# A change to a kernel

A Trainium2 kernel in raw Bass. Each change is traced through the code before it is run; then its result is given, and at the end why.

## The inputs

From the reference program:

~~~python
D_MODEL = 1024
BATCH = 1
SEQ = 512
DEPTH = 2
DEC_BATCH = 1
DEC_SEQ = 32
PAST_LEN = 128
CHUNK = 64
N_EVEN = (DEPTH + 1) // 2
N_ODD = DEPTH // 2
ALPHA = (2 * DEPTH) ** 0.25
BETA = (8 * DEPTH) ** -0.25
LN_EPS = 1e-5
D_MIX = D_MODEL
GLA_HEADS = 4
GLA_DV = D_MIX // 2 // GLA_HEADS
GLA_DK = GLA_DV // 2
GLA_GATE_RANK = 16
GLA_GATE_TAU = 16.0
POOL_GROUPS = 4
POOL_WIDTH = D_MIX // 2
POOL_CH = POOL_WIDTH // POOL_GROUPS
POOL_WINDOWS = (2, 4, 8, 16)
POOL_HIST = 15
D_IN_EVEN = 2 * GLA_HEADS * GLA_DK + 2 * GLA_HEADS * GLA_DV + GLA_GATE_RANK + POOL_WIDTH
MLA_HEADS = 8
MLA_NOPE = 64
MLA_ROPE = 32
MLA_V = 64
MLA_Q_RANK = 256
MLA_KV_RANK = 128
ROPE_THETA = 10000.0
ATTN_Q_BLOCK = 128
MLA_SCALE = (MLA_NOPE + MLA_ROPE) ** -0.5
GMLP_GROUPS = 4
GMLP_WIDTH = D_MIX - MLA_HEADS * MLA_V
GMLP_CH = GMLP_WIDTH // GMLP_GROUPS
GMLP_CHUNK = 128
D_IN_ODD = MLA_Q_RANK + MLA_KV_RANK + MLA_ROPE + 2 * GMLP_WIDTH
N_GROUPS = 4
EXPERTS_PER_GROUP = 8
TOP_K = 2
~~~

The reference program's inputs, by name, type and shape:

~~~text
x_prompt: float32 [1, 512, 1024]
x_sample: float32 [1, 32, 1024]
state_gla: float32 [1, 1, 4, 64, 128]
state_pool: float32 [1, 1, 15, 512]
cache_mla_ckv: float32 [1, 1, 128, 128]
cache_mla_kpe: float32 [1, 1, 128, 32]
w_in_even: float32 [1, 1024, 2064]
w_gate_up: float32 [1, 16, 256]
b_gate: float32 [1, 256]
gla_norm_g: float32 [1, 128]
pool_w: float32 [1, 4, 128, 128]
pool_scale: float32 [1, 512]
w_out_even: float32 [1, 1024, 1024]
w_in_odd: float32 [1, 1024, 1440]
mla_q_norm_g: float32 [1, 256]
mla_w_uq: float32 [1, 256, 768]
mla_kv_norm_g: float32 [1, 128]
mla_w_uk: float32 [1, 128, 512]
mla_w_uv: float32 [1, 128, 512]
gmlp_norm_g: float32 [1, 512]
gmlp_norm_b: float32 [1, 512]
gmlp_ws: float32 [1, 4, 128, 128]
gmlp_bs: float32 [1, 4, 128]
w_out_odd: float32 [1, 1024, 1024]
ln_mix_g: float32 [2, 1024]
ln_mix_b: float32 [2, 1024]
router_group_w: float32 [2, 1024, 4]
router_group_b: float32 [2, 4]
router_expert_w: float32 [2, 1024, 32]
router_expert_b: float32 [2, 32]
expert_w1: float32 [2, 32, 1024, 256]
expert_w3: float32 [2, 32, 1024, 256]
expert_w2: float32 [2, 32, 256, 1024]
ln_ffn_g: float32 [2, 1024]
ln_ffn_b: float32 [2, 1024]
~~~

## The kernel

This version passes the check below. Parts that the changes do not touch are left out, as marked.

~~~python
import concourse.bass as bass
from concourse import mybir
from contextlib import ExitStack
import numpy as np
F32 = mybir.dt.float32
I32 = mybir.dt.int32
U32 = mybir.dt.uint32
ALU = mybir.AluOpType
ACT = mybir.ActivationFunctionType
AX = mybir.AxisListType
P = 128
DM = 1024
KT = DM // P
SEQ, DEC, PAST = 512, 32, 128
TOK = SEQ + DEC
ROWS = [128, 128, 128, 128, 32]
NT = len(ROWS)
DEPTH = 2
ALPHA = float((2 * DEPTH) ** 0.25)
EPS = 1e-5
NE, DE = 32, 256
NG, EPG = 4, 8
SLOTS = 64
# ... lines 24 to 30 stand in the diff
HALF = DM // 2
MH, MN, MR, MV = 8, 64, 32, 64
QW, QR = MN + MR, 256
AW, MW = QR + P + MR, 512
SCALE = float((MN + MR) ** -0.5)
GH, GK, GV, GR = 4, 64, 128, 16
def put(table, name, array):
    a = np.zeros((P, array.shape[1]), np.float32)
    a[:array.shape[0]] = array
    table[name] = a
def constant_table():
    c = {}
    i = np.arange(P)
    put(c, "ident", np.eye(P))
    put(c, "tri_strict", (i[:, None] < i[None, :]) * 1.0)
    put(c, "tri_incl", (i[:, None] <= i[None, :]) * 1.0)
    put(c, "ones", np.ones((P, P)))
    put(c, "iota", np.tile(np.arange(P)[None, :], (P, 1)))
    tok = np.arange(NT)[None, :] * P + i[:, None]
    valid = tok < TOK
    put(c, "valid", valid * 1.0)
# ... lines 52 to 58 stand in the diff
    for w in (2, 4, 8, 16):
        inside = (i[:, None] <= i[None, :]) & (i[:, None] > i[None, :] - w)
        count = np.minimum(i[None, :] + 1, w)
        put(c, f"first{w}", inside / count - np.eye(P))
        put(c, f"window{w}", inside / w - np.eye(P))
        before = (i[:, None] - P) > (i[None, :] - w)
        put(c, f"before{w}", before / w)
        put(c, f"history{w}", ((np.arange(15)[:, None] - 15) > (np.arange(DEC)[None, :] - w)) / w)
    put(c, "causal", ((i[:, None] <= i[None, :]) & (chunk[:, None] == chunk[None, :])) * 1.0)
    inv = (10000.0 ** (-np.arange(16, dtype=np.float32) * 2.0 / 32)).astype(np.float32)
    pos = np.concatenate([np.arange(SEQ), PAST + np.arange(DEC)])
    pos = np.concatenate([pos, np.zeros(NT * P - TOK)]).astype(np.float32)
    ang = (pos[:, None] * inv[None, :]).astype(np.float32).reshape(NT, P, 16).transpose(1, 0, 2)
# ... lines 72 to 78 stand in the diff
    at, places = 0, {}
    for g in ("all", "route", "even", "rope"):
        first = at
        for name in groups[g]:
            places[name] = (at - first, c[name].shape[1])
            at += c[name].shape[1]
        places["group " + g] = (first, at - first)
    return np.ascontiguousarray(np.concatenate(list(c.values()), 1).astype(np.float32)), places
class Constants:
    def __init__(self, nc, ctx, S, group, name):
        first, width = S.places["group " + group]
        self.places, self.tile = S.places, ctx.enter_context(nc.sbuf_tensor(name, [P, width], F32))
        self.source = S.d["constants"][:, first:first + width]
    def __call__(self, name):
        at, width = self.places[name]
        return self.tile[:, at:at + width]
class Stage(ExitStack):
# ... lines 96 to 98 left out
    def sb(self, name, shape, dt=F32):
        return self.enter_context(self.nc.sbuf_tensor(self.prefix + name, shape, dt))
# ... lines 101 to 103 left out
    def __exit__(self, *exc):
        out = super().__exit__(*exc)
        if exc[0] is None and self.sems:
# ... lines 107 to 116 left out
class Norm:
    def __init__(self, nc, sb, sem, name, ring=2, by_act=False):
# ... lines 119 to 126 left out
        self.var, self.root, self.centred, self.scaled, self.done = (sem(name + s) for s in ("_var", "_root", "_centred", "_scaled", "_done"))
        self.chain = Chain(sem(name + "_dve"))
    def link(self, dve, ins):
        dve.wait_ge(self.chain.sem, self.chain.inc(ins))
    def vector(self, dve, t, n, src, dst):
# ... lines 132 to 135 left out
        if t == NT - 1:
            dve.wait_ge(self.done, t)
            self.finish(dve, t, n, src, dst)
    def statistics(self, dve, t, n, src):
        V, i = self.nc.vector, t % self.ring
# ... lines 141 to 146 left out
        self.link(dve, V.tensor_scalar(self.ve[0:n, i:i + 1], self.mv[0:n, i, 1:2], EPS, None, ALU.add))
        V.reciprocal(self.ve[0:n, i:i + 1], self.ve[0:n, i:i + 1]).then_inc(self.var, 1)
    def centre(self, dve, t, n, src):
        V, i = self.nc.vector, t % self.ring
        V.scalar_tensor_tensor(src[0:n, :], src[0:n, :], self.mv[0:n, i, 0:1], self.g[0:n, :], ALU.subtract, ALU.mult).then_inc(self.centred, 1)
    def finish(self, dve, t, n, src, dst):
        V, i = self.nc.vector, t % self.ring
        dve.wait_ge(self.root, t + 1)
        dve.wait_ge(self.centred, 1 if self.by_act else t + 1)
        V.scalar_tensor_tensor(dst[0:n, :], src[0:n, :], self.rstd[0:n, i:i + 1], self.b[0:n, :], ALU.mult, ALU.add).then_inc(self.done, 1)
# ... lines 157 to 165 left out
    def pool(self, pool, t, n, src, dst):
        G, i = self.nc.gpsimd, t % self.ring
        if t < NT - 1:
            if self.by_act:
# ... lines 170 to 172 left out
                G.tensor_tensor(dst[0:n, :], src[0:n, :], self.b[0:n, :], ALU.add).then_inc(self.done, 1)
# ... lines 174 to 178 left out
            G.tensor_tensor(dst[0:n, :], src[0:n, :], self.b[0:n, :], ALU.add).then_inc(self.done, 1)
class Weights(Stage):
    W13, W2 = KT * 2 * DE, 2 * DM
    def __init__(self, nc, S, layer):
        super().__init__(nc, f"w{layer}_")
        self.S, self.layer, self.more = S, layer, None
        self.in13 = [self.sem(f"in13_{j}") for j in range(NBUF)]
        self.in2 = [self.sem(f"in2_{j}") for j in range(NBUF)]
    def place(self, m):
        return m % NBUF
    def turn(self, m):
        return m // NBUF + 1
    def at(self, j):
        size = self.W13 + self.W2
        return self.S.shared[:, j * size:(j + 1) * size] if j < 2 else self.more[:, (j - 2) * size:(j - 1) * size]
    def w13(self, j):
        return self.at(j)[:, 0:self.W13].rearrange("p (i h k n) -> p i h k n", i=2, h=2, k=4)
    def w2(self, j):
        return self.at(j)[:, self.W13:].rearrange("p (f n) -> p f n", f=2)
    def load13(self, sp, e, j):
        for i, name in enumerate(("expert_w1", "expert_w3")):
            sp.dma_start(self.w13(j)[:, i, :, :, :], self.S.d[name][self.layer, bass.ds(e, 1), :, :].rearrange("e (h p k) n -> p (e h) k n", h=2, k=4)).then_inc(self.in13[j], 16)
    def load2(self, sp, e, j):
        sp.dma_start(self.w2(j), self.S.d["expert_w2"][self.layer, bass.ds(e, 1), :, :].rearrange("e (p f) n -> p (e f) n", f=2)).then_inc(self.in2[j], 16)
    def load_first(self, sp, places):
        for m in places:
            self.load13(sp, m, m)
            self.load2(sp, m, m)
class Logits:
    FIRST = 2 * (Weights.W13 + Weights.W2)
    def __init__(self, nc, S, W, order, banks):
        self.nc, self.S, self.W, self.order, self.banks = nc, S, W, order, banks
# ... lines 211 to 213 left out
        self.loaded, self.turned, self.copied, self.ready = (W.sem("logits_" + x) for x in ("loaded", "turned", "copied", "ready"))
    def load(self, sp):
        layer = self.W.layer
        sp.dma_start(self.wr[:, :, 0:NG], self.S.d["router_group_w"][layer].rearrange("(k p) n -> p k n", p=P)).then_inc(self.loaded, 16)
        sp.dma_start(self.wr[:, :, NG:], self.S.d["router_expert_w"][layer].rearrange("(k p) n -> p k n", p=P)).then_inc(self.loaded, 16)
    def turn(self, pe, i):
        t = self.order[i]
        n = ROWS[t]
        for h in range(2):
            m = 2 * i + h
            if m >= 4:
                pe.wait_ge(self.copied, m - 3)
            for q in range(4):
                k = 4 * h + q
                mm = self.nc.tensor.transpose(self.S.bank[self.banks[m % 4]][:, q * P:q * P + n], self.S.x_tok[0:n, t, k * P:(k + 1) * P], self.S.ident("ident")[0:n, 0:n])
            mm.then_inc(self.turned, 1)
# ... lines 230 to 238 left out
    def place(self, i, n):
        return self.S.bank[7 if i < NT - 1 else 6][0:n, i * 36:(i + 1) * 36]
    def product(self, pe, i):
# ... lines 242 to 245 left out
        for k in range(KT):
            mm = self.nc.tensor.matmul(self.place(i, n), self.ring[:, i % 2, k, 0:n], self.wr[:, k, :], start=(k == 0), stop=(k == KT - 1))
        mm.then_inc(self.ready, 1)
def out_products(T, lower, upper, t, catT, wo, rows):
    n = ROWS[t]
    if t < 4:
        for h, bank in enumerate((lower, upper)):
# ... lines 253 to 259 left out
def residual(V, lower, upper, t, x_tok, s):
    n = ROWS[t]
    parts = [(lower[0:n, :], HALF), (upper[0:n, :], HALF)] if t < 4 else [(lower[DEC * q:DEC * (q + 1), 0:256], 256) for q in range(4)]
    for i, (y, width) in enumerate(parts):
        cols = slice(i * width, (i + 1) * width)
        ins = V.scalar_tensor_tensor(s[0:n, cols], x_tok[0:n, t, cols], ALPHA, y, ALU.mult, ALU.add)
    return ins
ROOT_SEED = 519526879.0
def inverse_root(V, link, y, h, t, mean_square):
    link(V.tensor_scalar(h, mean_square, EPS, -0.5, ALU.add, ALU.mult))
    link(V.tensor_scalar(y.bitcast(I32), h.bitcast(I32), -0.5, ROOT_SEED, ALU.mult, ALU.add))
# ... lines 271 to 274 left out
class RowNorm:
    def __init__(self, nc, sb, sem, name, ring):
# ... lines 277 to 279 left out
        self.half, self.tmp = sb(name + "_half", [P, ring]), sb(name + "_tmp", [P, ring])
        self.done = sem(name + "_done")
        self.chain = Chain(sem(name + "_dve"))
    def link(self, dve, ins):
        dve.wait_ge(self.chain.sem, self.chain.inc(ins))
    def statistics(self, dve, i, n, src):
        V, r = self.nc.vector, i % self.ring
# ... lines 287 to 291 left out
    def finish(self, dve, i, n, src, dst):
        V, r = self.nc.vector, i % self.ring
        self.link(dve, V.scalar_tensor_tensor(src[0:n, :], src[0:n, :], self.mv[0:n, r, 0:1], self.g[0:n, :], ALU.subtract, ALU.mult))
        V.scalar_tensor_tensor(dst[0:n, :], src[0:n, :], self.rstd[0:n, r:r + 1], self.b[0:n, :], ALU.mult, ALU.add).then_inc(self.done, 1)
# ... lines 296 to 306 left out
def even_mixer(nc, S, W):
    bank, x_tok, ident = S.bank, S.x_tok, S.ident("ident")
# ... lines 309 to 316 left out
    OUT_BANKS = [(2, 3), (0, 1), (2, 3), (0, 1), (2, 3)]
    R = W.logits = Logits(nc, S, W, ORDERS[0], [0, 1, 4, 5])
    with Stage(nc, "m0_") as ctx:
        sb, sem = ctx.sb, ctx.sem
        C = Constants(nc, ctx, S, "even", "m0_const")
# ... lines 322 to 367 left out
        D = S.d
        @block.sync
        def _(sp):
            sp.dma_start(S.ident.tile[:], S.ident.source).then_inc(c_in, 16)
# ... lines 372 to 387 left out
            for j, t in enumerate(ORDER):
                sp.wait_ge(ln.done, j + 1)
# ... lines 390 to 393 left out
        def _(act):
# ... lines 395 to 399 left out
            act.dma_start(C.tile[:], C.source).then_inc(small, 16)
# ... lines 401 to 487 left out
        def _(dve):
            V = nc.vector
            def link(ins):
                dve.wait_ge(dch.sem, dch.inc(ins))
# ... lines 492 to 503 left out
            def output(j):
                t = ORDER[j]
                n = ROWS[t]
                lower, upper = (bank[i] for i in OUT_BANKS[j])
# ... lines 508 to 574 left out
        def _(pe):
# ... lines 576 to 613 left out
            def out_pool(j):
                lower, upper = (bank[i] for i in OUT_BANKS[j])
# ... lines 616 to 622 left out
            def out_heads(j):
                lower, upper = (bank[i] for i in OUT_BANKS[j])
                pe.wait_ge(a_c, j + 1)
                out_half(T, lower, upper, ORDER[j], cat(j), wo, range(0, 4)).then_inc(p_y, 1)
            def between(j, i):
# ... lines 628 to 733 left out
            for i in range(NT):
                if i < NT - 1:
                    pe.wait_ge(ln.done, PLACE[R.order[i]] + 1)
# ... lines 737 to 739 left out
def odd_mixer(nc, S, W):
    bank, x_tok, ident, D = S.bank, S.x_tok, S.ident("ident"), S.d
    KEYS = SEQ + PAST + DEC
    FIRST, FW = [0, AW, AW + MW], [AW, MW, MW]
    KPOS = [0, 128, 256, 384, SEQ + PAST]
    with Stage(nc, "m1_") as ctx:
        sb = ctx.sb
# ... lines 747 to 750 left out
        with Stage(nc, "m1w_") as wc, ExitStack() as inner:
            w = [S.shared[:, KT * FIRST[c]:KT * (FIRST[c] + FW[c])].rearrange("p (k n) -> p k n", k=KT) for c in range(3)]
            at = KT * (FIRST[2] + FW[2])
# ... lines 754 to 762 left out
            C = Constants(nc, pc, S, "rope", "m1_const")
# ... lines 764 to 812 left out
            def _(act):
# ... lines 814 to 817 left out
                act.dma_start(C.tile[:], C.source).then_inc(ws_in, 16)
# ... lines 819 to 884 left out
                for i in range(8):
                    pair, part = i // 2, i % 2
# ... lines 887 to 890 left out
                    A.activation(kT[0:MN, 2 * pair + 1, keys], bank[i % 4][MN:P, 0:width], ACT.Copy).then_inc(a_k, 1)
            @block.vector
            def _(dve):
                V = nc.vector
                def link(ins):
                    dve.wait_ge(dch.sem, dch.inc(ins))
# ... lines 897 to 905 left out
                def rotated_keys(slot, rows):
                    at = KPOS[slot] if slot < NT else SEQ
# ... lines 908 to 927 left out
                for t, n in enumerate(ROWS):
# ... lines 929 to 936 left out
                    at = QR + P
# ... lines 938 to 959 left out
            def _(pool):
# ... lines 961 to 965 left out
                for t, n in enumerate(ROWS):
# ... lines 967 to 969 left out
                    G.tensor_tensor(gv[0:n, i, :], gv[0:n, i, :], vb[0:n, :], ALU.add).then_inc(g_vn, 1)
                pool.wait_ge(g_vn, NT)
            @block.tensor
            def _(pe):
# ... lines 974 to 991 left out
                def small_transposes(slot, rows, latents):
# ... lines 993 to 996 left out
                    T.transpose(bank[3][0:QW, 384:384 + rows], kst[0:rows, slot, :], ident[0:rows, 0:rows]).then_inc(p_small, 1)
# ... lines 998 to 1043 left out
                for i in range(8):
                    pair, part = i // 2, i % 2
# ... lines 1046 to 1052 left out
                    T.matmul(bank[i % 4][:, 0:keys.stop - keys.start], wuk[:, pair * P:(pair + 1) * P], ckvT[:, keys], start=True, stop=True).then_inc(p_k, 1)
                pe.wait_ge(a_qT, NT)
                for i, (at, rows) in enumerate([(0, P), (128, P), (256, P), (384, P), (SEQ, PAST), (SEQ + PAST, DEC)]):
                    if i >= 4:
                        pe.wait_ge(d_val, NT + 2 + i - 3)
                    T.matmul(bank[4 + i % 4][0:rows, :], ckvT[:, at:at + rows], wuv[:], start=True, stop=True).then_inc(p_val, 1)
        with Stage(nc, "m1a_") as ac:
# ... lines 1060 to 1077 left out
            KB = [[(k, k * P, P) for k in range(t + 1)] for t in range(4)] + [[(4, SEQ, PAST), (5, SEQ + PAST, DEC)]]
# ... lines 1079 to 1082 left out
            def _(sp):
# ... lines 1084 to 1088 left out
                for t, n in enumerate(ROWS):
                    sp.wait_ge(ln.done, t + 1)
                    sp.dma_start(S.x_rows.rearrange("(t h) c -> t (h c)", h=2)[t * P:t * P + n, :], x_tok[0:n, t, :]).then_inc(S.x_stored, 16)
            @block.tensor
            def _(pe):
                T = nc.tensor
                def scores(i):
                    t, h = items[i]
                    n, first = ROWS[t], KB[t][0][1]
                    if i >= 3:
                        pe.wait_ge(a_p, i - 2)
                    T.matmul(bank[i % 3][0:n, 0:WIDTH[t]], qT[:, h, t * P:t * P + n], kT[:, h, first:first + WIDTH[t]], start=True, stop=True).then_inc(p_s, 1)
                def turn(i):
                    t, h = items[i]
                    n = ROWS[t]
                    pe.wait_ge(a_p, i + 1)
                    if i >= 2:
                        pe.wait_ge(d_pT, i - 1)
                    for b, (_, at, rows) in enumerate(KB[t]):
                        mm = T.transpose(bank[3 + i % 2][0:rows, b * P:b * P + n], pr[0:n, i % 3, b * P:b * P + rows], ident[0:n, 0:n])
                    mm.then_inc(p_pT, 1)
# ... lines 1110 to 1119 left out
                def turn_u(t, into):
                    n = ROWS[t]
                    for k in range(4):
                        mm = T.transpose(bank[into][:, k * P:k * P + n], u[0:n, t, k * P:(k + 1) * P], ident[0:n, 0:n])
                    mm.then_inc(p_u, 1)
                def turn_att(t, into):
                    n = ROWS[t]
                    pe.wait_ge(d_att, t + 1)
                    for k in range(4):
                        mm = T.transpose(bank[into][:, k * P:k * P + n], att[0:n, 2 * k:2 * k + 2, :].rearrange("p h d -> p (h d)"), ident[0:n, 0:n])
# ... lines 1130 to 1142 left out
                for i, (t, h) in enumerate(items):
                    if i + 2 < N_ITEMS:
                        scores(i + 2)
                    turn(i)
# ... lines 1147 to 1167 left out
                LAST = NT - 1
                pe.wait_ge(a_p, N_ITEMS)
                turn_u(LAST, 0)
# ... lines 1171 to 1173 left out
                turn_att(LAST, 1)
# ... lines 1175 to 1178 left out
                for i in range(NT):
                    if i < NT - 1:
                        pe.wait_ge(ln.done, i + 1)
                        R.turn(pe, i)
# ... lines 1183 to 1215 left out
            def _(dve):
                V = nc.vector
                def link(ins):
                    dve.wait_ge(dch.sem, dch.inc(ins))
                def maximum(i):
# ... lines 1221 to 1227 left out
                    link(V.reduce_max(mx[0:n, j:j + 1], bank[j][0:n, 0:WIDTH[t]], AX.X))
# ... lines 1229 to 1249 left out
                def output(t):
                    lower, upper = (bank[6], bank[7]) if t < 4 else (bank[2], None)
                    dve.wait_ge(p_y, t + 1)
                    link(residual(V, lower, upper, t, x_tok, x_tok[:, t, :]))
# ... lines 1254 to 1268 left out
                        ln.statistics(dve, t - 2, ROWS[t - 2], x_tok[:, t - 2, :])
                    if h == 2 and t >= 2:
                        if t == 2:
                            dve.wait_ge(ln_in, 32)
                        normed(t - 2)
                normalise(NT - 1)
                ln.statistics(dve, NT - 2, P, x_tok[:, NT - 2, :])
                normed(NT - 2)
                output(NT - 1)
                ln.statistics(dve, NT - 1, DEC, x_tok[:, NT - 1, :])
                normed(NT - 1)
            @block.gpsimd
            def _(pool):
                pool.wait_ge(ln.done, NT)
# ... lines 1283 to 1294 stand in the diff
        gcur = sb("e_gcur", [P, 2], I32)
        with Stage(nc, L) as rc:
            rb, rs = rc.sb, rc.sem
            C = Constants(nc, rc, S, "route", L + "const")
            R = W.logits
            SAMPLE, FINAL = R.order.index(4), NT - 1
            bias = rb("r_b", [P, NG + NE])
            lg = rb("r_lg", [P, NT, NG + NE])
            g8 = rb("r_g8", [P, NT, 8])
            gm = rb("r_gm", [P, NT, 8])
            gi = rb("r_gi", [P, NT, 8], U32)
            gsel = rb("r_gsel", [P, NT])
            pen = rb("r_pen", [P, NT, NG])
            em = rb("r_em", [P, NT, NE])
# ... lines 1309 to 1320 left out
            ranki, fl, po = (rb("r_" + x, [P, 2 * NT], I32) for x in ("ranki", "fl", "po"))
            psel = rb("r_psel", [P, 2 * NT])
            free = S.shared[:, R.FIRST:]
            widths = [2 * NT * SLOTS, 2 * NT * MAXB, 2 * NT * MAXB]
# ... lines 1325 to 1330 left out
            cmpb = rb("r_cmpb", [NE, OVER])
            base = rb("r_base", [P, NE])
            row = rb("r_row", [1, 64])
            tmp1 = rb("r_tmp1", [1, 64])
            nb1 = rb("r_nb1", [1, 1])
            tok2 = rb("r_tok2", [P, MAXB], I32)
# ... lines 1337 to 1343 left out
            def _(sp):
                sp.dma_start(bias[:, 0:NG], S.d["router_group_b"][layer:layer + 1, :].to_broadcast([P, NG])).then_inc(w_in, 16)
                sp.dma_start(bias[:, NG:], S.d["router_expert_b"][layer:layer + 1, :].to_broadcast([P, NE])).then_inc(w_in, 16)
                sp.dma_start(C.tile[:], C.source).then_inc(w_in, 16)
                W.load_first(sp, range(2, NBUF))
# ... lines 1349 to 1354 left out
            def _(pe):
                T = nc.tensor
                R.turn(pe, FINAL)
# ... lines 1358 to 1360 left out
                for i in range(FINAL):
                    T.matmul(bank[1][0:NE, 0:1], A[:, i, :], C("ones")[:, 0:1], start=(i == 0), stop=False)
                T.matmul(bank[0][:, 0:FINAL * NE], C("tri_strict"), A[:, 0:FINAL, :].rearrange("p t e -> p (t e)"), start=True, stop=False, skip_group_check=True)
                for i in range(FINAL):
                    T.matmul(bank[0][:, (i + 1) * NE:NT * NE].rearrange("p (t e) -> p t e", e=NE), C("ones"),
                             A[:, i:i + 1, :].to_broadcast([P, NT - 1 - i, NE]), start=False, stop=False, skip_group_check=True)
                pe.wait_ge(d_top, 2)
                T.matmul(bank[1][0:NE, 0:1], A[:, FINAL, :], C("ones")[:, 0:1], start=False, stop=True).then_inc(p_count, 1)
                T.matmul(bank[0][:, FINAL * NE:NT * NE], C("tri_strict"), A[:, FINAL, :], start=False, stop=True, skip_group_check=True).then_inc(p_count, 1)
                pe.wait_ge(d_blocks, 1)
                T.matmul(bank[2][:, 0:NE], nblkb[:], C("tri_strict")[0:NE, 0:NE], start=True, stop=True).then_inc(p_base, 1)
                T.matmul(bank[3][0:NE, 0:1], C("tri_incl")[0:NE, 0:NE], nblk[:], start=True, stop=True).then_inc(p_base, 1)
                for half in range(2):
                    pe.wait_ge(d_place, half + 1)
                    for i in range(NT * half, NT * (half + 1)):
                        mm = T.matmul(bank[5][0:SLOTS, 0:MAXB], ohp[:, i, :], val[:, i, :], start=(i == 0), stop=(i == 2 * NT - 1))
                mm.then_inc(p_place, 1)
                pe.wait_ge(d_over, 1)
                T.matmul(bank[4][0:1, 0:OVER], C("ones")[0:NE, 0:1], cmpb[:], start=True, stop=True).then_inc(p_over, 1)
# ... lines 1380 to 1387 left out
            def _(dve):
                V = nc.vector
                def link(ins):
                    dve.wait_ge(dch.sem, dch.inc(ins))
# ... lines 1392 to 1394 left out
                def choose(first, last):
                    s, c = slice(first, last), last - first
                    dve.wait_ge(R.ready, last)
                    if first <= SAMPLE < last:
                        ins = V.tensor_tensor(lg[0:DEC, SAMPLE, :], R.place(SAMPLE, DEC), bias[0:DEC, :], ALU.add)
                    full = [i for i in range(first, last) if i != SAMPLE]
                    if full:
                        a, b = full[0], full[-1] + 1
                        ins = V.tensor_tensor(lg[:, a:b, :], bank[7 if b < NT else 6][:, a * 36:b * 36].rearrange("p (t n) -> p t n", n=36),
                                              bias[:].unsqueeze(1).to_broadcast([P, b - a, 36]), ALU.add)
                    link(ins)
                    link(V.tensor_copy(g8[:, s, 0:NG], lg[:, s, 0:NG]))
                    for i in range(first, last):
                        ins = V.max(gm[:, i, :], g8[:, i, :])
                    link(ins)
                    for i in range(first, last):
# ... lines 1411 to 1413 left out
                    link(V.tensor_tensor(pen[:, s, :], C("iota")[:, 0:NG].unsqueeze(1).to_broadcast([P, c, NG]),
                                         gsel[:, s].unsqueeze(2).to_broadcast([P, c, NG]), ALU.not_equal))
                    for i in range(first, last):
                        ins = V.scalar_tensor_tensor(em[:, i, :].rearrange("p (g e) -> p g e", g=NG), pen[:, i, :].unsqueeze(2).to_broadcast([P, NG, EPG]),
                                                     -BIG, lg[:, i, NG:].rearrange("p (g e) -> p g e", g=NG), ALU.mult, ALU.add)
                    link(ins)
                    for i in range(first, last):
                        ins = V.max(ev[:, i, :], em[:, i, :])
                    link(ins)
                    for i in range(first, last):
# ... lines 1424 to 1426 left out
                    for k in range(2):
                        ins = V.tensor_tensor(oh[:, s, k, :], C("iota")[:, 0:NE].unsqueeze(1).to_broadcast([P, c, NE]),
                                              esel[:, s, k:k + 1].to_broadcast([P, c, NE]), ALU.is_equal)
                    link(ins)
                    if first <= SAMPLE < last:
                        link(V.tensor_scalar(oh[:, SAMPLE, :, :], oh[:, SAMPLE, :, :], C("valid")[:, 4:5], None, ALU.mult))
                    link(V.tensor_tensor(A[:, s, :], oh[:, s, 0, :], oh[:, s, 1, :], ALU.add))
# ... lines 1434 to 1440 left out
                link(V.tensor_scalar(cmp9[:], C("fills")[0:NE, :], cnt[:], None, ALU.is_lt))
                link(V.reduce_sum(nblk[:], cmp9[:, 1:9], AX.X))
# ... lines 1443 to 1447 left out
                link(V.reduce_sum(rank[:].rearrange("p (t k) -> p t k", k=2), prod[:], AX.X))
# ... lines 1449 to 1453 left out
                V.tensor_tensor(ohp, C("iota")[:, 0:SLOTS].unsqueeze(1).to_broadcast([P, 2 * NT, SLOTS]),
                                psel[:].unsqueeze(2).to_broadcast([P, 2 * NT, SLOTS]), ALU.is_equal)
                dve.wait_ge(p_base, 1)
                link(V.scalar_tensor_tensor(base[:], C("iota")[:, 0:NE], -1.0, bank[2][:, 0:NE], ALU.mult, ALU.add))
                link(V.tensor_tensor(prod[:].rearrange("p t k e -> p (t k) e"), oh[:].rearrange("p t k e -> p (t k) e"),
                                     base[:].unsqueeze(1).to_broadcast([P, 2 * NT, NE]), ALU.mult))
                link(V.reduce_sum(later[:].rearrange("p (t k) -> p t k", k=2), prod[:], AX.X))
                link(V.scalar_tensor_tensor(later[:], blk[:], float(NE - 1), later[:], ALU.add, ALU.add))
                link(V.scalar_tensor_tensor(later[:], blk[:], 1.0, later[:], ALU.is_ge, ALU.mult))
                link(V.tensor_tensor(bsel[:], later[:], esel[:].rearrange("p t k -> p (t k)"), ALU.add))
                for half in range(2):
                    s = slice(NT * half, NT * (half + 1))
                    link(V.tensor_tensor(ohb[:, s, :], C("iota")[:, 0:MAXB].unsqueeze(1).to_broadcast([P, NT, MAXB]),
                                         bsel[:, s].unsqueeze(2).to_broadcast([P, NT, MAXB]), ALU.is_equal))
                    V.tensor_tensor(val[:, s, :], ohb[:, s, :], C(f"assignment{layer}")[:, s].unsqueeze(2).to_broadcast([P, NT, MAXB]), ALU.mult).then_inc(d_place, 1)
                dve.wait_ge(p_base, 2)
                link(V.tensor_copy(bend[:], bank[3][0:NE, 0:1]))
                V.tensor_scalar(cmpb[:], C("iota")[0:NE, 0:OVER], bend[:], None, ALU.is_ge).then_inc(d_over, 1)
                dve.wait_ge(a_exp, 4)
                V.tensor_scalar(rden[:], ed[:], 1.0, None, ALU.add)
                link(V.reduce_sum(gp[:], ge[:], AX.X))
                link(V.tensor_tensor(rden[:], rden[:], gp[:], ALU.mult))
                link(V.reciprocal(gates[:, :, 0], rden[:]))
                link(V.tensor_tensor(gates[:, :, 1], gates[:, :, 0], ed[:], ALU.mult))
                dve.wait_ge(p_place, 1)
                for h in range(2):
                    ins = V.tensor_scalar(sidx[SLOTS * h:SLOTS * (h + 1), 0:MAXB], bank[5][0:SLOTS, 0:MAXB], ABSENT + h, None, ALU.add)
                link(ins)
                link(V.tensor_scalar(tok2[:], sidx[:, 0:MAXB], 2, 1, ALU.arith_shift_right, ALU.logical_shift_left))
                link(V.tensor_scalar(gidx[:, 0:MAXB], tok2[:], C("half"), None, ALU.add))
                dve.wait_ge(p_over, 1)
# ... lines 1485 to 1496 stand in the diff
            up = eb("e_up", [SLOTS, 2, 512])
            hsum = eb("e_hsum", [SLOTS, 2, 512])
            sil = eb("e_sil", [SLOTS, 2, DE])
            hid = eb("e_hid", [SLOTS, 2, DE])
            hidT = eb("e_hidT", [P, 2, 2, SLOTS])
            ysb = eb("e_y", [P, 2, HALF])
            scur = eb("e_scur", [P, 2], I32)
            xg_in = [es(f"xg_in{j}") for j in range(2)]
            y_out = [es(f"y_out{j}") for j in range(2)]
            xT_ps, xT_sb, h_ps, h_up, h_sum = es("xT_ps"), es("xT_sb"), es("h_ps"), es("h_up"), es("h_sum")
            h_sil, hid_sb, hT_ps, hT_sb, y_ps, y_sb = es("h_sil"), es("hid_sb"), es("hT_ps"), es("hT_sb"), es("y_ps"), es("y_sb")
            going, g_cp, s_cp = es("going"), es("g_cp"), es("s_cp")
# ... lines 1509 to 1537 stand in the diff
                    nc.gpsimd.indirect_dma_start(
# ... lines 1539 to 1548 stand in the diff
                    pool.sem_inc(going, 1)
                    nc.gpsimd.indirect_dma_start(
                        out=S.y_rows, out_offset=bass.IndirectOffsetOnAxis(ap=scur[:, j:j + 1].bitcast(U32), axis=0),
# ... lines 1552 to 1698 stand in the diff
        cb, cs = cc.sb, cc.sem
        yin = cb("y", [P, 3, 2, DM])
        s = cb("s", [P, NT, DM])
        ln = Norm(nc, cb, cs, "ffn", ring=NT, by_act=True)
        y_in = [cs(f"y_in{j}") for j in range(3)]
        ln_w, summed, first, p_xT, a_xT = cs("ln_w"), cs("summed"), cs("first"), cs("p_xT"), cs("a_xT")
        block = cc.enter_context(nc.Block(no_gpsimd_drain=True))
        @block.sync
        def _(sp):
            for t, n in enumerate(ROWS):
                if t >= 3:
                    sp.wait_ge(summed, t - 2)
                sp.dma_start(yin[0:n, t % 3, :, :], S.y_pairs[t * P:t * P + n, :, :]).then_inc(y_in[t % 3], 16)
                if t == 0:
# ... lines 1713 to 1716 left out
            if layer == DEPTH - 1:
                for t, n in enumerate(ROWS):
                    sp.wait_ge(ln.done, t + 1)
# ... lines 1720 to 1722 left out
        def _(act):
            A = nc.scalar
            def turn(t):
                n = ROWS[t]
                for h in range(2):
                    act.wait_ge(p_xT, 2 * t + h + 1)
                    A.activation(turned[0][:, 4 * h:4 * h + 4, t * P:t * P + n],
                                 bank[(2 * t + h) % 4][:].rearrange("p (k n) -> p k n", k=4)[:, :, 0:n], ACT.Copy).then_inc(a_xT, 1)
            for t, n in enumerate(ROWS):
                A.activation(s[0:n, t, :], x_tok[0:n, t, :], ACT.Copy, scale=ALPHA).then_inc(first, 1)
            for t, n in enumerate(ROWS):
                ln.scalar(act, t, n, s[:, t, :])
                if turned and t >= 1:
                    turn(t - 1)
            if turned:
                turn(NT - 1)
        @block.vector
        def _(dve):
            V = nc.vector
            for t, n in enumerate(ROWS):
                src = s[0:n, t, :]
                dve.wait_ge(y_in[t % 3], 16 * (t // 3 + 1))
                dve.wait_ge(first, t + 1)
                for k in range(2):
                    ln.link(dve, V.scalar_tensor_tensor(src, yin[0:n, t % 3, k, :], gates[0:n, ORDERS[layer].index(t), k:k + 1], src, ALU.mult, ALU.add))
# ... lines 1748 to 1752 left out
        def _(pool):
# ... lines 1754 to 1756 left out
            pool.wait_ge(ln.done, NT)
        @block.tensor
        def _(pe):
            if turned:
                for t, n in enumerate(ROWS):
                    pe.wait_ge(ln.done, t + 1)
                    for h in range(2):
# ... lines 1764 to 1766 left out
                        for q in range(4):
                            k = 4 * h + q
                            mm = nc.tensor.transpose(bank[i % 4][:, q * P:q * P + n], x_tok[0:n, t, k * P:(k + 1) * P], ident[0:n, 0:n])
                        mm.then_inc(p_xT, 1)
def stream_step(nc, d, o, places):
    with ExitStack() as ctx:
        S = State()
        S.d, S.o, S.places = d, o, places
        S.x_tok = ctx.enter_context(nc.sbuf_tensor("x_tok", [P, NT, DM], F32))
        S.ident = Constants(nc, ctx, S, "all", "ident")
        S.bank = [ctx.enter_context(nc.psum_tensor(f"bank{i}", [P, 512], F32)) for i in range(8)]
        S.shared = ctx.enter_context(nc.sbuf_tensor("shared", [P, max(4 * KT * 512, 2 * (Weights.W13 + Weights.W2) + KT * TOK)], F32))
# ... lines 1779 to 1782 left out
        S.x_rows = nc.dram_tensor("x_rows", [2 * TOK, HALF], F32, kind="Internal").ap()
        S.y_rows = nc.dram_tensor("y_rows", [4 * TOK, HALF], F32, kind="Internal").ap()
        S.y_pairs = S.y_rows.rearrange("(t k h) c -> t k (h c)", k=2, h=2)
        S.OUT_ODD = 16 * (4 + 2 * NT + 1)
        with Weights(nc, S, 0) as W:
            even_mixer(nc, S, W)
            moe(nc, S, W)
        with Weights(nc, S, 1) as W:
            odd_mixer(nc, S, W)
            moe(nc, S, W)
# ... lines 1793 to 1826 left out
~~~

## The check

Each version is built for the chip and then run in the instruction-level simulator with its race detector on. The run must end, and the outputs must be finite and agree with the reference within bounds. A version can fail by a data race, a semaphore race, a deadlock, NaN or inf, wrong values, a read of memory that it has not written, or a refusal by the build. The simulator fills memory that was never written with NaN and refuses most reads of bytes that still belong to an earlier tile.

## Change 1, to the kernel above

~~~diff
--- before.py
+++ after.py
@@ -24,7 +24,7 @@
 OVER = 2 * TOK // SLOTS + 1
 MAXB = NE + OVER
 NBUF = 6
-PEELED = 28
+PEELED = NE - 1
 BIG = 1e30
 ABSENT = 131072.0
 ORDERS = [[4, 0, 1, 2, 3], [0, 1, 2, 3, 4]]
@@ -52,7 +52,6 @@
     for layer, order in enumerate(ORDERS):
         put(c, f"assignment{layer}", ((4 * tok[:, order, None] + 2 * np.arange(2) - ABSENT) * valid[:, order, None]).reshape(P, 2 * NT))
     put(c, "fills", np.tile(np.arange(9)[None, :] * SLOTS, (P, 1)))
-    put(c, "pairs", np.tile(np.arange(OVER // 2)[None, :] * 2.0, (P, 1)))
     put(c, "half", (i[:, None] >= SLOTS) * 1.0)
     chunk = i // 64
     put(c, "gate_sum", ((i[:, None] <= i[None, :]) & (chunk[:, None] == chunk[None, :])) / 16.0)
@@ -72,7 +71,7 @@
     put(c, "upto", (i[:, None] <= i[None, :]) * 1.0)
     put(c, "cos", np.cos(ang).reshape(P, NT * 16))
     put(c, "sin", np.sin(ang).reshape(P, NT * 16))
-    groups = {"all": ["ident"], "route": ["tri_strict", "tri_incl", "ones", "iota", "valid", "assignment0", "assignment1", "fills", "pairs", "half"],
+    groups = {"all": ["ident"], "route": ["tri_strict", "tri_incl", "ones", "iota", "valid", "assignment0", "assignment1", "fills", "half"],
               "rope": ["cos", "sin", "upto"]}
     groups["even"] = [n for n in c if all(n not in g for g in groups.values())]
     c = {n: c[n] for g in ("all", "route", "even", "rope") for n in groups[g]}
@@ -1283,12 +1282,15 @@
 def moe(nc, S, W):
     bank, x_tok, ident, gates = S.bank, S.x_tok, S.ident("ident"), S.gates
     layer, place, turn = W.layer, W.place, W.turn
-    LAST = [place(PEELED), place(PEELED + 1)]
+    LAST = place(PEELED)
+    ONE = PEELED % 2
+    TURNS = (PEELED + 1) // 2
     L = f"l{layer}_"
     with Stage(nc, L) as ctx:
         sb = ctx.sb
         W.more = sb("more", [P, (NBUF - 2) * (W.W13 + W.W2)])
         meta = sb("meta", [1, 64], I32)
+        need = sb("need", [1, 64], I32)
         gidx = sb("gidx", [P, MAXB + 2], I32)
         sidx = sb("sidx", [P, MAXB + 2], I32)
         xg = sb("e_xg", [P, 2, HALF])
@@ -1485,12 +1487,13 @@
                 link(V.tensor_copy(row[:, 0:OVER], bank[4][0:1, 0:OVER]))
                 link(V.tensor_scalar(tmp1[:, 0:OVER], row[:, 0:OVER], float(NE), None, ALU.is_lt))
                 link(V.reduce_sum(nb1[:], tmp1[:, 0:OVER], AX.X))
-                link(V.tensor_scalar(tmp1[:, 0:OVER // 2], C("pairs")[0:1, :], nb1[:], None, ALU.is_lt))
-                link(V.reduce_sum(nb1[:], tmp1[:, 0:OVER // 2], AX.X))
-                V.tensor_scalar(meta[:, MAXB:MAXB + 1], nb1[:], 2.0, float(NE - 4), ALU.mult, ALU.add)
-                V.tensor_scalar(meta[:, MAXB + 1:MAXB + 2], nb1[:], 2.0, float(NE - 2 - PEELED), ALU.mult, ALU.add)
+                V.tensor_scalar(meta[:, MAXB:MAXB + 1], nb1[:], 1.0, float(NE), ALU.mult, ALU.add)
+                V.tensor_scalar(meta[:, MAXB + 1:MAXB + 2], nb1[:], 1.0, 1.0, ALU.mult, ALU.add)
+                V.tensor_copy(need[:, 0:MAXB], C("iota")[0:1, 0:MAXB])
+                V.memset(gidx[:, MAXB:MAXB + 2], 2 * TOK)
                 V.tensor_copy(meta[:, 0:NE], C("iota")[0:1, 0:NE])
                 link(V.tensor_scalar(meta[:, NE:MAXB], row[:, 0:OVER], float(NE - 1), None, ALU.min))
+                link(V.memset(need[:, PEELED:PEELED + 1], PEELED - NBUF + 1))
         with Stage(nc, L) as ec:
             eb, es = ec.sb, ec.sem
             xTs = eb("e_xT", [P, 2, 4, P])
@@ -1509,29 +1512,28 @@
             block = ec.enter_context(nc.Block(no_gpsimd_drain=True))
             @block.sync
             def _(sp):
-                for m in range(NBUF, PEELED + 2):
+                for m in range(NBUF, PEELED):
                     j = place(m)
                     sp.wait_ge(h_ps, m - NBUF + 1)
                     W.load13(sp, m, j)
                     sp.wait_ge(y_ps, m - NBUF + 1)
                     W.load2(sp, m, j)
-                tail = sp.value_load(meta[0:1, MAXB:MAXB + 1], min_val=NE - 4, max_val=MAXB - 4)
-                with sp.Fori(PEELED + 2, tail + 4, 2) as b:
-                    for j in range(2):
-                        sp.wait_ge(h_ps, b + j - 1)
-                        e = sp.value_load(meta[0:1, bass.ds(b + j, 1)], min_val=0, max_val=NE - 1)
-                        W.load13(sp, e, LAST[j])
-                        sp.wait_ge(y_ps, b + j - 1)
-                        W.load2(sp, e, LAST[j])
+                end = sp.value_load(meta[0:1, MAXB:MAXB + 1], min_val=NE, max_val=MAXB)
+                with sp.Fori(PEELED, end, 1) as m:
+                    e = sp.value_load(meta[0:1, bass.ds(m, 1)], min_val=0, max_val=NE - 1)
+                    done = sp.value_load(need[0:1, bass.ds(m, 1)], min_val=1, max_val=MAXB)
+                    sp.wait_ge(h_ps, done)
+                    W.load13(sp, e, LAST)
+                    sp.wait_ge(y_ps, done)
+                    W.load2(sp, e, LAST)
             @block.gpsimd
             def _(pool):
-                tail = pool.value_load(meta[0:1, MAXB:MAXB + 1], min_val=NE - 4, max_val=MAXB - 4)
+                end = pool.value_load(meta[0:1, MAXB:MAXB + 1], min_val=NE, max_val=MAXB)
                 pool.wait_ge(S.x_stored, 16 * NT * (layer + 1))
                 pool.sem_inc(xT_ps, 2)
                 gather_bound, scatter_bound = pool.to_reg(2 * TOK - 1), pool.to_reg(4 * TOK - 1)
-                def gather(b, j):
-                    m = b + j
-                    pool.wait_ge(xT_ps, m + 1)
+                def gather(m, j, lone=0):
+                    pool.wait_ge(xT_ps, m + 1 + lone)
                     nc.gpsimd.tensor_copy(gcur[:, j:j + 1], gidx[:, bass.ds(m, 1)]).then_inc(g_cp, 1)
                     pool.wait_ge(g_cp, m + 1)
                     pool.sem_inc(going, 1)
@@ -1539,10 +1541,9 @@
                         out=xg[:, j, :], out_offset=None, in_=S.x_rows,
                         in_offset=bass.IndirectOffsetOnAxis(ap=gcur[:, j:j + 1].bitcast(U32), axis=0),
                         bounds_check=gather_bound, oob_is_err=False).then_inc(xg_in[j], 16)
-                def scatter(b, j, first=False):
-                    m = b + j
-                    if not first:
-                        pool.wait_ge(y_out[j], b * 8)
+                def scatter(m, j, done):
+                    if done is not None:
+                        pool.wait_ge(y_out[j], done)
                     nc.gpsimd.tensor_copy(scur[:, j:j + 1], sidx[:, bass.ds(m, 1)]).then_inc(s_cp, 1)
                     pool.wait_ge(s_cp, m + 1)
                     pool.wait_ge(y_sb, m + 3)
@@ -1552,147 +1553,150 @@
                         in_=ysb[:, j, :], in_offset=None,
                         bounds_check=scatter_bound, oob_is_err=False).then_inc(y_out[j], 16)
                 gather(0, 0)
-                gather(0, 1)
+                gather(1, 1)
                 gather(2, 0)
-                gather(2, 1)
-                scatter(0, 0, first=True)
+                gather(3, 1)
+                scatter(0, 0, None)
                 gather(4, 0)
-                scatter(0, 1, first=True)
-                with pool.Fori(2, tail, 2) as b:
-                    gather(b + 2, 1)
-                    scatter(b, 0)
+                scatter(1, 1, None)
+                with pool.Fori(2, PEELED - 3, 2) as b:
+                    gather(b + 3, 1)
+                    scatter(b, 0, b * 8)
                     gather(b + 4, 0)
-                    scatter(b, 1)
-                gather(tail + 2, 1)
-                scatter(tail, 0)
-                scatter(tail, 1)
-                for j in range(2):
-                    scatter(tail + 2, j)
-                for j in range(2):
-                    pool.wait_ge(y_out[j], tail * 8 + 32)
+                    scatter(b + 1, 1, b * 8)
+                gather(PEELED, ONE)
+                scatter(PEELED - 3, 0, (PEELED - 3) * 8)
+                gather(PEELED + 1, ONE, lone=1)
+                scatter(PEELED - 2, 1, (PEELED - 3) * 8)
+                scatter(PEELED - 1, 0, (PEELED - 1) * 8)
+                with pool.Fori(PEELED, end, 1) as m:
+                    gather(m + 2, ONE, lone=1)
+                    scatter(m, ONE, (m - (PEELED - TURNS + 1)) * 16)
+                pool.wait_ge(y_out[0], TURNS * 16)
+                rounds = pool.value_load(meta[0:1, MAXB + 1:MAXB + 2], min_val=1, max_val=OVER)
+                pool.wait_ge(y_out[ONE], rounds * 16 + 16 * (TURNS - 1))
+                pool.wait_ge(xg_in[ONE], rounds * 16 + 16 * (TURNS + 1))
             @block.tensor
             def _(pe):
-                end = pe.value_load(meta[0:1, MAXB + 1:MAXB + 2], min_val=NE - 2 - PEELED, max_val=MAXB - 2 - PEELED)
-                tail = end + PEELED - 2
-                def x_transposes(b, j, between=None):
-                    pe.wait_ge(xg_in[j], b * 8 + 16)
+                end = pe.value_load(meta[0:1, MAXB:MAXB + 1], min_val=NE, max_val=MAXB)
+                def x_transposes(j, gathered, between=None):
+                    pe.wait_ge(xg_in[j], gathered)
                     for q in range(4):
                         mm = nc.tensor.transpose(bank[j][:, q * P:(q + 1) * P], xg[:, j, q:HALF:4], ident)
                         if between and q == 0:
                             between(j)
                     mm.then_inc(xT_ps, 1)
-                def up_products(b, j, r=None):
-                    m = b + j
-                    at, loads = (place(m), 32 * turn(m)) if r is None else (LAST[j], r * 16 + 32 * turn(PEELED + j))
+                def up_products(m, j, at, loads, lone=0):
                     pe.wait_ge(W.in13[at], loads)
                     pe.wait_ge(xT_sb, m + 1)
-                    pe.wait_ge(h_sum, m + 1)
+                    pe.wait_ge(h_sum, m + 1 + lone)
                     for q in range(4):
                         for h in range(2):
                             mm = nc.tensor.matmul(bank[2 + j][SLOTS * h:SLOTS * (h + 1), :], xTs[:, j, q, SLOTS * h:SLOTS * (h + 1)],
                                                   W.w13(at)[:, :, h, q, :], start=(q == 0), stop=(q == 3))
                     mm.then_inc(h_ps, 1)
-                def hid_ready(b, j):
-                    pe.wait_ge(hid_sb, b + j + 1)
+                def hid_ready(m):
+                    pe.wait_ge(hid_sb, m + 1)
                 def hid_transposes(j):
                     for f in range(2):
                         mm = nc.tensor.transpose(bank[4 + j][:, f * SLOTS:(f + 1) * SLOTS], hid[:, j, f:DE:2], ident[0:SLOTS, 0:SLOTS])
                     mm.then_inc(hT_ps, 1)
-                def down_products(b, j, r=None):
-                    at, loads = (place(b + j), 16 * turn(b + j)) if r is None else (LAST[j], r * 8 + 16 * turn(PEELED + j))
+                def down_products(m, j, at, loads, lone=0):
                     pe.wait_ge(W.in2[at], loads)
-                    pe.wait_ge(hT_sb, b + j + 1)
-                    pe.wait_ge(y_sb, b + j + 1)
+                    pe.wait_ge(hT_sb, m + 1)
+                    pe.wait_ge(y_sb, m + 1 + lone)
                     for f in range(2):
                         for h in range(2):
                             mm = nc.tensor.matmul(bank[6 + j][SLOTS * h:SLOTS * (h + 1), :], hidT[:, j, f, :],
                                                   W.w2(at)[:, f, h * HALF:(h + 1) * HALF], start=(f == 0), stop=(f == 1))
                     mm.then_inc(y_ps, 1)
-                x_transposes(0, 0)
-                x_transposes(0, 1)
-                up_products(0, 0)
-                def pair(b, r=None, after=None):
-                    up_products(b, 1, r)
-                    hid_ready(b, 0)
-                    x_transposes(b + 2, 0, between=hid_transposes)
-                    down_products(b, 0, r)
-                    up_products(b + 2, 0, after)
-                    hid_ready(b, 1)
-                    x_transposes(b + 2, 1, between=hid_transposes)
-                    down_products(b, 1, r)
-                for b in range(0, PEELED, 2):
-                    pair(b)
-                with pe.Fori(0, end, 2) as r:
-                    pair(r + PEELED, r, r + 2)
-                hid_ready(tail + 2, 0)
-                up_products(tail + 2, 1, end)
-                hid_transposes(0)
-                hid_ready(tail + 2, 1)
-                down_products(tail + 2, 0, end)
-                hid_transposes(1)
-                down_products(tail + 2, 1, end)
+                def up(m):
+                    up_products(m, m % 2, place(m), 32 * turn(m))
+                def down(m):
+                    down_products(m, m % 2, place(m), 16 * turn(m))
+                x_transposes(0, 16)
+                x_transposes(1, 16)
+                up(0)
+                for m in range(PEELED - 1):
+                    if m % 2 == 0:
+                        up(m + 1)
+                    hid_ready(m)
+                    x_transposes(m % 2, 16 * (m // 2 + 2), between=hid_transposes)
+                    down(m)
+                    if m % 2 == 0:
+                        up(m + 2)
+                hid_ready(PEELED - 1)
+                hid_transposes((PEELED - 1) % 2)
+                down(PEELED - 1)
+                with pe.Fori(PEELED, end, 1) as m:
+                    up_products(m, ONE, LAST, (m - PEELED + turn(PEELED)) * 32, lone=1)
+                    hid_ready(m)
+                    x_transposes(ONE, (m - (PEELED - TURNS - 1)) * 16, between=hid_transposes)
+                    down_products(m, ONE, LAST, (m - PEELED + turn(PEELED)) * 16, lone=1)
             @block.scalar
             def _(act):
-                tail = act.value_load(meta[0:1, MAXB:MAXB + 1], min_val=NE - 4, max_val=MAXB - 4)
-                def x_copy(b, j):
-                    act.wait_ge(xT_ps, b + j + 3)
+                end = act.value_load(meta[0:1, MAXB:MAXB + 1], min_val=NE, max_val=MAXB)
+                def x_copy(m, j):
+                    act.wait_ge(xT_ps, m + 3)
                     nc.scalar.activation(xTs[:, j, :, :].rearrange("p k n -> p (k n)"), bank[j][:], ACT.Copy).then_inc(xT_sb, 1)
-                def upper(b, j):
-                    act.wait_ge(h_ps, b + j + 1)
+                def upper(m, j):
+                    act.wait_ge(h_ps, m + 1)
                     nc.scalar.activation(up[:, j, :], bank[2 + j][SLOTS:P, :], ACT.Copy).then_inc(h_up, 1)
-                def swish(b, j):
-                    act.wait_ge(h_sum, b + j + 3)
+                def swish(m, j):
+                    act.wait_ge(h_sum, m + 3)
                     nc.scalar.activation(sil[:, j, :], hsum[:, j, 0:DE], ACT.Silu).then_inc(h_sil, 1)
                 x_copy(0, 0)
-                x_copy(0, 1)
+                x_copy(1, 1)
                 upper(0, 0)
                 swish(0, 0)
-                with act.Fori(0, tail + 2, 2) as b:
-                    upper(b, 1)
+                with act.Fori(0, PEELED - 1, 2) as b:
+                    upper(b + 1, 1)
                     x_copy(b + 2, 0)
-                    swish(b, 1)
+                    swish(b + 1, 1)
                     upper(b + 2, 0)
-                    x_copy(b + 2, 1)
+                    x_copy(b + 3, 1)
                     swish(b + 2, 0)
-                upper(tail + 2, 1)
-                swish(tail + 2, 1)
+                with act.Fori(PEELED, end, 1) as m:
+                    upper(m, ONE)
+                    x_copy(m + 1, ONE)
+                    swish(m, ONE)
             @block.vector
             def _(dve):
-                tail = dve.value_load(meta[0:1, MAXB:MAXB + 1], min_val=NE - 4, max_val=MAXB - 4)
+                end = dve.value_load(meta[0:1, MAXB:MAXB + 1], min_val=NE, max_val=MAXB)
                 nc.vector.memset(hsum[:, 0, 0:1], 0.0).then_inc(h_sum, 2)
                 nc.vector.memset(ysb[:, 0, 0:1], 0.0).then_inc(y_sb, 2)
                 dve.wait_ge(h_sum, 2)
                 dve.wait_ge(y_sb, 2)
-                def hidden(b, j):
-                    m = b + j
+                def hidden(m, j):
                     dve.wait_ge(h_up, m + 1)
                     nc.vector.tensor_tensor(hsum[:, j, :], bank[2 + j][0:SLOTS, :], up[:, j, :], ALU.add).then_inc(h_sum, 1)
                     dve.wait_ge(h_sil, m + 1)
                     nc.vector.tensor_tensor(hid[:, j, :], sil[:, j, :], hsum[:, j, DE:2 * DE], ALU.mult).then_inc(hid_sb, 1)
-                def hid_copy(b, j):
-                    dve.wait_ge(hT_ps, b + j + 1)
+                def hid_copy(m, j):
+                    dve.wait_ge(hT_ps, m + 1)
                     nc.vector.tensor_copy(hidT[:, j, :, :].rearrange("p f n -> p (f n)"), bank[4 + j][:, 0:P]).then_inc(hT_sb, 1)
-                def y_copy(b, j, first=False):
-                    dve.wait_ge(y_ps, b + j + 1)
-                    if not first:
-                        dve.wait_ge(y_out[j], b * 8)
+                def y_copy(m, j, done):
+                    dve.wait_ge(y_ps, m + 1)
+                    if done is not None:
+                        dve.wait_ge(y_out[j], done)
                     nc.vector.tensor_copy(ysb[:, j, :], bank[6 + j][:]).then_inc(y_sb, 1)
-                def pair(b, first=False):
+                def pair(b, done):
                     hid_copy(b, 0)
-                    hidden(b, 1)
-                    y_copy(b, 0, first)
-                    hid_copy(b, 1)
+                    hidden(b + 1, 1)
+                    y_copy(b, 0, done)
+                    hid_copy(b + 1, 1)
                     hidden(b + 2, 0)
-                    y_copy(b, 1, first)
+                    y_copy(b + 1, 1, done)
                 hidden(0, 0)
-                pair(0, first=True)
-                with dve.Fori(2, tail + 2, 2) as b:
-                    pair(b)
-                hid_copy(tail + 2, 0)
-                hidden(tail + 2, 1)
-                y_copy(tail + 2, 0)
-                hid_copy(tail + 2, 1)
-                y_copy(tail + 2, 1)
+                pair(0, None)
+                with dve.Fori(2, PEELED - 1, 2) as b:
+                    pair(b, b * 8)
+                hid_copy(PEELED - 1, 0)
+                y_copy(PEELED - 1, 0, (PEELED - 1) * 8)
+                with dve.Fori(PEELED, end, 1) as m:
+                    hidden(m, ONE)
+                    hid_copy(m, ONE)
+                    y_copy(m, ONE, (m - (PEELED - TURNS + 1)) * 16)
 def combine(nc, S, layer, turned=None):
     bank, x_tok, ident, gates = S.bank, S.x_tok, S.ident("ident"), S.gates
     with Stage(nc, f"c{layer}_") as cc:
~~~

### Trace

1. Diff in order.
- `PEELED` goes from 28 to `NE - 1`. The constant `pairs` leaves both the table and the route group.
- `moe` gets a scalar `LAST`, `ONE`, `TURNS`, and a new tile `need` [1,64] I32.
- Route tail on DVE: the pair rounding goes. `meta[:,MAXB]` and `meta[:,MAXB+1]` change meaning. `need` is written and `gidx[:,MAXB:MAXB+2]` is memset.
- SP: static loads run to PEELED, then a one-block loop into `LAST`.
- Pool: new gather/scatter order, `lone`, and final waits on `y_out`, `xg_in`.
- PE: blocks 0..30 unrolled, then a one-block loop on slot 1 (banks 1, 3, 5, 7).
- ACT and DVE: paired loops with constant bounds, then one-block loops.

2. Numbers. OVER = 1088//64+1 = 18, MAXB = 50, PEELED = 31, ONE = 1, TURNS = 16, LAST = 31%6 = 1, turn(31) = 6. `end` = 32+nb1, where nb1 counts blocks with `row` < 32. An expert holds at most 544 assignments, so 8 extra blocks; 1088 assignments give at most 16 extra. `rounds` = nb1+1 ≤ 17, inside `max_val=OVER`; `end` ≤ 48, inside MAXB.

3. Names and removed constant. `pairs` was read only in one of the removed lines; `groups["even"]` takes whatever is in no list, and `pairs` is in neither now. NE is defined above line 24. No `tail` survives. `def up(m)` on PE shadows the tile `up` only inside that function; ACT and DVE still see the tile.

4. Who writes `need`? `V.tensor_copy(need[:, 0:MAXB], iota)`, then `link(V.memset(need[:, PEELED:PEELED + 1], 26))`. Could the memset land before the copy? Between them stands `link(V.tensor_scalar(meta[:, NE:MAXB]...))`, whose wait follows the copy on a strict FIFO engine. The last link waits for the memset before the stage ends. need[31] = 26 and need[m] = m for m ≥ 32. `gidx` columns 50 and 51 are disjoint from the linked write of 0:MAXB; value 1088 exceeds the bound 1087, so those rows are skipped.

5. Weights. Place 1 receives m = 1, 7, 13, 19, 25, 31. SP for m=31 waits h_ps ≥ 26 and y_ps ≥ 26, so block 25 has finished with place 1. For m=32 it waits 32 and 32, so block 31 is done. PE for m=31 waits in13 ≥ 6·32 = 192 and in2 ≥ 96, six loads; m=32 waits 224 and 112. A new load starts only after PE passed the earlier count, so two loads never share a wait. Place 1 lies in `S.shared`; does another user touch it meanwhile? The route scratch starts at `R.FIRST`, beyond both places, and the sync block printed in full holds no other load.

6. Gathers. Order: 0,1,2,3,4, then b=2..26 gives 5..30, then 31, 32, then m+2 from 33. `g_cp` therefore counts in order. Gather m needs transposes of block m-2: xT_ps = 2+(m-1) = m+1. Gather 31 waits 32, transposes 0..29. Gather 32 reuses slot 1 after block 31 and waits 34 = 2+32, right. Gather 33 waits 35. PE: at m=29 `16*(14+2)` = 256, the sixteenth slot-1 gather, block 31. Loop m=31: (31-14)·16 = 272, block 32. Each gather starts after the preceding one in its slot was consumed, so `gcur` is also safe.

7. Scatters. 0, 1, then 2..27, 28, 29, 30, then m. Scatter 28 waits y_out[0] ≥ 224 (14 even ones), 29 waits y_out[1] ≥ 224, 30 waits 240 (15), 31 waits (31-16)·16 = 240, 32 waits 256. Final: y_out[0] ≥ 256 is 16 evens; y_out[1] ≥ 16·(15+rounds); xg_in[1] ≥ 16·(17+rounds), namely odds 1..29, 31, 32, plus one per trip. All match.

8. ACT. x_copy reaches 31 at b=28 and `upper` reaches 30. Trip 31: upper(31) waits h_ps ≥ 32; x_copy(32) waits xT_ps ≥ 35. It overwrites `xTs[1]` after upper(31) proved the products done. swish(31) waits h_sum ≥ 34, hidden(31).

9. PE banks in the lone loop. up_products(32) waits h_sum ≥ 34, so hidden(31) has read bank 3, and upper(31) before it. Transposes of 32 into bank 1 follow the xT_sb ≥ 32 wait. Bank 5 is rewritten after down(31) waited hT_sb ≥ 32. Bank 7: down(32) waits y_sb ≥ 34, y_copy(31). Every one closes.

10. DVE. b runs 2..28, so `hidden` reaches 30, `y_copy` reaches 29, then hid_copy(30), y_copy(30, 240). Trip m: hidden(m), hid_copy(m), y_copy(m). hidden(32) rewrites `hid[1]` after hid_copy(31) waited the transposes; hid_copy(32) rewrites `hidT[1]` after y_copy(31) waited y_ps ≥ 32. `sil` and `up` are guarded by h_sum and h_ps in turn.

11. Can the pool order deadlock? Gather 32 stands before scatter 29 and needs transposes of 31, which need hidden(29), up(30), down(28). down(28) needs y_copy(26), which needs even scatters through 24, already issued; hidden(29) follows y_copy(27), which needs odd scatters through 25. In trip 31 gather 33 precedes scatter 31 and needs transposes of 32: hidden(31) follows y_copy(30), needing scatter 28, issued. Trip 32 repeats: hidden(32) follows y_copy(31), needing scatter 29. No cycle.

12. Tail trip, m = end-1. PE transposes block `end` and ACT copies it; nothing uses it. Its gather was issued a trip earlier, and gather end+1 waits xT_ps ≥ end+3, which the last transposes give. `gidx` is at most column 51 of 52, all written: empty slots hold an ABSENT-derived index, the last two 1088. The last x_copy is followed on ACT by a swish that DVE waits for.

13. Space. The Trainium skill's SBUF page gives about 208 KiB usable, about 212,800 bytes. x_tok 20480, ident 512, shared 16640·4 = 66560, more 98304, xg 4096; meta and need 512; gidx and sidx about 448; gcur, scur, gates about 128. The expert stage: 4096·4 (xTs, up, hsum, y) + 2048·2 + 1024 = 21504. Sum 212544, leaving only a few hundred bytes. Lines 1779 to 1782 are left out and could hold another tile; the printed terms fit, but narrowly. `need` adds 256.

14. Weighing. Counts, banks, slots and scatter totals agree on first, middle and last trips, and no cycle appears. The riskiest new access is slot 1 reused by consecutive blocks, closed by `pe.wait_ge(h_sum, m + 1 + lone)` and its twins. What remains is the tight space and the builder's treatment of the register bounds. The forecast is a pass.

Verdict before the run: it passes the check (chance of passing: 79 in 100).

### Result

The version deadlocked.

~~~text
DeadlockException: Deadlock detected!
simulate(): machine quiescent with 8 timeline(s) still parked — deadlock:
  Core 0: PE waits for DVE, DVE waits for ACT, ACT waits for PE.
  The program has branches, so an instruction said to be still to come may never run.
  Core 0: PE is stuck at I-7833 (FusedRegOps, just before kernel.py:1585): l0_s_hid_sb (Sem129) is 31 and must be >= 32. DVE I-3276 (TensorTensor, kernel.py:1674) would add 1, but DVE is stuck at it.
  Core 0: DVE is stuck at I-3276 (TensorTensor, kernel.py:1674): l0_s_h_sil (Sem128) is 31 and must be >= 32. ACT I-3190 (Activation, kernel.py:1647) would add 1, but comes 2 instructions after I-3186, where ACT is stuck.
  Core 0: ACT is stuck at I-3186 (Activation, kernel.py:1641): l0_s_xT_ps (Sem123) is 34 and must be >= 35. PE I-3114 (Matmult, kernel.py:1585) would add 1, but comes 6 instructions after I-7833, where PE is stuck.
  Core 0: PL is stuck at I-7826 (FusedRegOps, just before kernel.py:1537): l0_s_xT_ps (Sem123) is 34 and must be >= 35. PE I-3114 (Matmult, kernel.py:1585) would add 1, but comes 6 instructions after I-7833, where PE is stuck.
  Core 0: SP is stuck at I-3304 (EventSemaphore): barrier_Pool_Activation_PE_DVE_SP_release (Sem97) is 0 and must be >= 1. PL I-3306 (EventSemaphore, just before kernel.py:106) would add 4, but comes 20 instructions after I-7826, where PL is stuck; 17 more instructions would add to it.
~~~

## Trying a fix

The message shows a cycle of three engines in trip m = 31. PE, before the transposes at line 1585, waits hid_sb >= 32 from `hid_ready(31)`. DVE inside `hidden(31)` waits h_sil >= 32, which only `swish(31)` gives. ACT stands before it, in `x_copy(32)`, waiting xT_ps >= 35. The count 34 is 2 from Pool plus blocks 0 to 31; the 35th needs PE's transposes of block 32, which follow `hid_ready(31)`. The change set this off with `x_copy(m + 1, ONE)` before `swish(m, ONE)`. In the paired loop the copy before a swish belongs to transposes gated by the previous block's hid_sb. The lone loop must issue the swish first. Swapping on ACT keeps PE's interleaving of the two transposes; no other printed loop has this inversion.

~~~diff
--- before.py
+++ after.py
@@ -1659,6 +1659,6 @@
                 with act.Fori(PEELED, end, 1) as m:
                     upper(m, ONE)
+                    swish(m, ONE)
                     x_copy(m + 1, ONE)
-                    swish(m, ONE)
             @block.vector
             def _(dve):
~~~

`swish(31)` now needs only h_sum >= 34, given by `hidden(31)` after `upper(31)`. It releases hid_sb 32, the transposes of 32, xT_ps 35, and then the copy that the next trip's products await. Counts stay the same, and `upper(m)` still guards `xTs`. The new risk is that the last `x_copy` has no later ACT instruction or waiting reader, so it rests on the block's closing barrier. A second hidden fault in the lone loop is possible, but its counts recount cleanly. Chance of passing: 86 in 100.

The patched version passed the check.

The run confirms that the one swap ends the deadlock, and that the lone loop's counts close for the number of trips the check's inputs gave; the patched version was not run on a chip. The patch cures the fault and gives up no part of the change. PE could instead issue the transposes of block m + 1 before `hid_ready(m)`, without `between`; no run tested that.

## Why change 1 failed

The deciding rule, from the Trainium skill's PSUM page, is that the ScalarE queue is strict FIFO: an instruction behind an unmet wait cannot supply what that wait needs. A chip would hang too, since the waits are unsatisfiable (not run).

Before the change the block copied ahead of `swish(b, 1)` was b + 2, whose transposes stand behind `hid_ready(b, 0)`. The swish of block b had already been issued, so ACT never waited on a step of its own further down.

The trace in hindsight. Step 11 went wrong. It examined only cycles through the pool and wrote that block 32's transposes need "hidden(31) follows y_copy(30)". It left out the other wait in `hidden`, `dve.wait_ge(h_sil, m + 1)`. Step 8 had listed the wait of `x_copy(32)` and then `swish(31)`, but never asked which engine gives the awaited count. Asking that leads from `x_copy(m + 1, ONE)` back to the line under it, through printed lines alone.

Step 12's remark that the last `x_copy` "is followed on ACT by a swish that DVE waits for" states the fault's order and treats it as protection. In the patched version that copy comes last on ACT, and the check passed. Step 14's "no cycle appears" repeats the false conclusion of step 11. The semaphore values recounted in steps 5 to 7 hold; step 13's space worry did not stop the build.

To carry over. When a two-slot pipelined loop becomes a one-block loop, redo the order within each in-order engine: for a wait on the next block's product placed before the current block's last step, follow that product back and see whether it needs that step, or any other step that stands behind the wait on the same engine.
